# A change to a kernel

A Trainium2 kernel in raw Bass. Each change is traced through the code before it is run; then its result is given, and at the end why.

## The inputs

From the reference program:

~~~python
D_MODEL = 1024
BATCH = 1
SEQ = 512
DEPTH = 2
GRID_W = 64
CTX_LEN = 256
N_MIXERS = 2
N_A_LAYERS = (DEPTH + N_MIXERS - 1) // N_MIXERS
N_B_LAYERS = DEPTH // N_MIXERS
D_RNN = D_MODEL
CONV_W = 4
LRU_BLOCKS = 8
LRU_BLOCK = D_RNN // LRU_BLOCKS
LRU_C = 8.0
MLA_HEADS = 16
QK_NOPE = 64
QK_ROPE = 32
QK_DIM = QK_NOPE + QK_ROPE
V_DIM = 64
Q_LORA = 384
KV_LORA = 256
ROPE_FREQS = QK_ROPE // 4
ROPE_BASE = 10000.0
Q_BLOCK = 128
ATTN_SCALE = QK_DIM ** -0.5
N_EXPERTS = 16
D_EXPERT = 1024
CAPACITY_FACTOR = 2
EPS = 1e-6
kernel_name = "hybrid_rglru_mla_ecmoe_dit"
_drawn_inputs = setup_inputs
def setup_inputs(seed: int = 0) -> dict:
    key = jax.random.key(seed)
    ks = jax.random.split(key, 32)
    f32 = jnp.float32
    nrm = lambda k, shape, s: jax.random.normal(k, shape, f32) * s
    a0 = jax.random.uniform(ks[12], (N_A_LAYERS, 2, D_RNN), f32, 0.9, 0.999)
    return {
        "x": nrm(ks[0], (BATCH, SEQ, D_MODEL), 1.0),
        "c": nrm(ks[1], (BATCH, D_MODEL), 1.0),
        "ctx": nrm(ks[2], (BATCH, CTX_LEN, D_MODEL), 1.0),
        "c_ctx": nrm(ks[3], (D_MODEL,), 1.0),
        "ada_w": nrm(ks[4], (DEPTH, D_MODEL, 6 * D_MODEL), 0.5 * D_MODEL ** -0.5),
        "ada_b": nrm(ks[5], (DEPTH, 6 * D_MODEL), 0.01),
        "norm_mix": 1.0 + nrm(ks[6], (DEPTH, D_MODEL), 0.01),
        "norm_ffn": 1.0 + nrm(ks[7], (DEPTH, D_MODEL), 0.01),
        "norm_final": 1.0 + nrm(ks[8], (D_MODEL,), 0.01),
        "lru_w_in": nrm(ks[9], (N_A_LAYERS, D_MODEL, 2 * D_RNN), D_MODEL ** -0.5),
        "lru_conv_w": nrm(ks[10], (N_A_LAYERS, CONV_W, D_RNN), CONV_W ** -0.5),
        "lru_conv_b": nrm(ks[11], (N_A_LAYERS, D_RNN), 0.01),
        "lru_gate_w": nrm(ks[13], (N_A_LAYERS, 2, 2, LRU_BLOCKS, LRU_BLOCK, LRU_BLOCK), LRU_BLOCK ** -0.5),
        "lru_gate_b": nrm(ks[14], (N_A_LAYERS, 2, 2, D_RNN), 0.01),
        "lru_lambda": jnp.log(a0) - jnp.log1p(-a0),
        "lru_w_out": nrm(ks[15], (N_A_LAYERS, D_RNN, D_MODEL), D_RNN ** -0.5),
        "mla_w_in": nrm(ks[16], (N_B_LAYERS, D_MODEL, Q_LORA + KV_LORA + QK_ROPE), D_MODEL ** -0.5),
        "mla_q_norm": 1.0 + nrm(ks[17], (N_B_LAYERS, Q_LORA), 0.01),
        "mla_kv_norm": 1.0 + nrm(ks[18], (N_B_LAYERS, KV_LORA), 0.01),
        "mla_w_uq": nrm(ks[19], (N_B_LAYERS, Q_LORA, MLA_HEADS * QK_DIM), Q_LORA ** -0.5),
        "mla_w_ukv": nrm(ks[20], (N_B_LAYERS, KV_LORA, MLA_HEADS * (QK_NOPE + V_DIM)), KV_LORA ** -0.5),
        "mla_w_o": nrm(ks[21], (N_B_LAYERS, MLA_HEADS * V_DIM, D_MODEL), (MLA_HEADS * V_DIM) ** -0.5),
        "moe_router": nrm(ks[22], (DEPTH, D_MODEL, N_EXPERTS), D_MODEL ** -0.5),
        "moe_w_up": nrm(ks[23], (DEPTH, N_EXPERTS, D_MODEL, 2 * D_EXPERT), D_MODEL ** -0.5),
        "moe_w_down": nrm(ks[24], (DEPTH, N_EXPERTS, D_EXPERT, D_MODEL), D_EXPERT ** -0.5),
    }
def setup_inputs(seed=0):
    import zlib
    import numpy as np
    out = dict(_drawn_inputs(seed))
    spreads = {}
    factors = {'ctx': 2.748,
     'ada_b': 3.467,
     'norm_mix': 8.0,
     'norm_ffn': 8.0,
     'norm_final': 36.629,
     'lru_conv_b': 5.348,
     'lru_gate_b': 8.0,
     'mla_q_norm': 22.359,
     'mla_kv_norm': 24.216}
    for name, (base, spread) in spreads.items():
        noise = np.random.default_rng([zlib.crc32(name.encode()), seed]).standard_normal(out[name].shape)
        drawn = base * np.exp(spread * noise) if base else spread * noise
        out[name] = __import__('jax').numpy.asarray(drawn.astype(out[name].dtype))
    for name, factor in factors.items():
        out[name] = (out[name] * factor).astype(out[name].dtype)
    return out
~~~

## The kernel

This version passes the check below. Parts that the changes do not touch are left out, as marked.

~~~python
from contextlib import ExitStack
import numpy as np
import concourse.bass as bass
from concourse import mybir
ALU = mybir.AluOpType
ACT = mybir.ActivationFunctionType
F32 = mybir.dt.float32
F32R = mybir.dt.float32r
U32 = mybir.dt.uint32
AX_X = mybir.AxisListType.X
P = 128
RING = 8
BANK = 512
EPS = 1e-6
LRU_C = 8.0
# ... lines 16 to 20 left out
    def step(self, ins):
        self.n = self.n + 1
        ins.then_inc(self.sem, 1)
        self.eng.wait_ge(self.sem, self.n)
def build(nc, x, c, ctx, c_ctx, ada_w, ada_b, norm_mix, norm_ffn, norm_final, lru_w_in, lru_conv_w, lru_conv_b,
          lru_gate_w, lru_gate_b, lru_lambda, lru_w_out, mla_w_in, mla_q_norm, mla_kv_norm, mla_w_uq, mla_w_ukv,
          mla_w_o, moe_router, moe_w_up, moe_w_down, rope, out):
    TL, D = x.shape[1], x.shape[2]
    TC = ctx.shape[1]
    T = TL + TC
    KD = D // P
    TLT, TT = TL // P, T // P
    L, E = moe_router.shape[0], moe_router.shape[2]
    F = moe_w_down.shape[2]
    CAPL, CAPC = 2 * TL // E, 2 * TC // E
# ... lines 36 to 38 left out
    ROPE = mla_w_in.shape[2] - QL - KVL
    H = 16
    NOPE = mla_w_uq.shape[2] // H - ROPE
    QK = NOPE + ROPE
# ... lines 43 to 46 left out
    KQ, KKV = QL // P, KVL // P
    FQ = ROPE // 4
    SCALE = float(QK) ** -0.5
    CONV = lru_conv_w.shape[1]
    MODW = 2 * D
    MZ = QL + KVL + ROPE
# ... lines 53 to 56 left out
    normed = nc.dram_tensor("normed", [T, D], F32).ap()
    NCH = 21
    EARLY = (14, 15, 16, 17, 18, 19, 20)
# ... lines 60 to 68 stand in the diff
            slot_turns[slot] += 1
    blocks = [("u", 0), ("u", 1)]
    for n in range(KD):
# ... lines 72 to 75 left out
    def in_name(p):
        kind, n = blocks[p]
        return ("lru_in", n // 2 + (KD // 2 if kind == "u" else 0))
    SIDE = [(1, 0, 4), (1, 4, 8), (2, 0, 3), (2, 3, 6), (2, 6, 8), (3, 0, 3), (3, 3, 6), (3, 6, 8)]
    plan = [("in", 0), ("in", 1)]
    for n in range(KD):
# ... lines 82 to 90 left out
        if k1 == KD:
            plan.append(("turn", g))
        if n + 2 < KD:
            plan.append(("in", at_block["u", n + 2]))
    def plan_chunk(item):
        return {"in": lambda: in_name(item[1]), "gate": lambda: ("gate", item[2]), "ada": lambda: item, "turn": lambda: None}[item[0]]()
# ... lines 97 to 102 stand in the diff
        if name is not None and name not in place:
            slot = min(range(RING), key=lambda q: free_at[q])
            assert free_at[slot] < i
            chunk(name, slot)
            free_at[slot] = last_use[name]
    for j in range(4):
        slot = min(range(RING), key=lambda q: free_at[q])
        chunk(("lru_out", j), slot)
        free_at[slot] = len(plan) + j
    Y_SLOT = min(range(RING), key=lambda q: free_at[q])
    opened([Y_SLOT])
    free_at[Y_SLOT] = len(plan) + 4 + KD
    for k in range(KD):
        slot = min([q for q in range(RING) if q != Y_SLOT], key=lambda q: free_at[q])
        chunk(("ada", 4, k), slot)
        free_at[slot] = len(plan) + 4 + k
# ... lines 119 to 148 left out
    for slot in range(NCH):
        free_at[slot] = now + (2 if slot < 4 or slot in WO_SLOTS else 0 if slot < RING else 1 if slot in EARLY else 3)
    now += 4
    queue(expert_order(1), range(NCH))
    with ExitStack() as es:
        def sb(name, shape, dt=F32, st=es):
            return st.enter_context(nc.sbuf_tensor("sb_" + name, shape, dt))
        def sem(name):
            return es.enter_context(nc.semaphore(name))
        wide = es.enter_context(nc.psum_tensor("wide", [P, 4, BANK], F32))
        duo = es.enter_context(nc.psum_tensor("duo", [P, 2, BANK], F32))
# ... lines 160 to 169 left out
        pA = sb("pA", [P, 48])
        pB = sb("pB", [P, 96])
        modc = [sb("modc0", [P, 96]), sb("modc1", [P, 96])]
        cols = sb("cols", [P, 14, KD])
# ... lines 174 to 179 left out
        lam = sb("lam", [P, 8, 16])
# ... lines 181 to 186 left out
        st, (rowsA, rowsB) = phase(("rowsA", [P, P], F32), ("rowsB", [P, P], F32))
# ... lines 188 to 244 left out
        st, (xg, xT, sg, sg_c, hid, hid_c, hidT, hidT_c, ye, yc, yd, mod_a, mod_b, gffn, ring_x, modbias, silu_c) = phase(
            ("xg", [P, D], F32), ("xT", [P, KD, CAP[0]], F32), ("sg", [P, BANK], F32), ("sg_c", [P, BANK], F32),
            ("hid", [P, BANK], F32), ("hid_c", [P, BANK], F32), ("hidT", [P, 4, P], F32), ("hidT_c", [P, 4, 2 * CAPC], F32),
            ("ye", [P, D], F32), ("yc", [P, D], F32), ("yd", [P, BANK], F32), ("mod_a", [P, KD, CAP[0]], F32),
            ("mod_b", [P, KD, CAP[0]], F32), ("gffn", [P, D], F32),
            ("ring_x", [P, NCH - RING, 2048], F32), ("modbias", [P, 2, BANK], F32), ("silu_c", [P, KD, 32], F32))
# ... lines 251 to 265 left out
        landed = [sem(f"landed{s}") for s in range(NCH)]
        used = [sem(f"used{s}") for s in range(NCH)]
        s_const, s_parA, s_parB, s_router = [sem(n) for n in ("s_const", "s_parA", "s_parB", "s_router")]
        s_partr, s_pcol, s_silu_c = [sem(n) for n in ("s_partr", "s_pcol", "s_silu_c")]
        s_modev, s_modst, s_modtr, s_modcol = [sem(n) for n in ("s_modev", "s_modst", "s_modtr", "s_modcol")]
        s_bias = [sem("s_bias0"), sem("s_bias1")]
        s_x0 = [sem(f"s_x0{t}") for t in range(TT)]
        s_x = [sem(f"s_x{t}") for t in range(TT)]
        s_rms, s_xn, s_xtr, s_hTa, s_hTd = [sem(n) for n in ("s_rms", "s_xn", "s_xtr", "s_hTa", "s_hTd")]
# ... lines 275 to 309 left out
        s_dve, s_act = sem("s_dve"), sem("s_act")
        s_dloop = sem("s_dloop")
        NCONST = 16
        def ring_at(name):
            return chunk_at(place[name][0])
# ... lines 315 to 318 left out
        B_CONV, B_CB, B_GB, B_LAM = 0, CONV * KD, CONV * KD + KD, CONV * KD + KD + 4 * KD
        B_QN = B_LAM + 2 * KD
        B_KVN = B_QN + KQ
        NB = B_KVN + KKV
# ... lines 323 to 338 left out
        def out_w(lay, k):
            name = ("w_o" if lay else "lru_out", k // 2)
            half = slice((k % 2) * D, (k % 2 + 1) * D)
# ... lines 342 to 368 left out
        def turn_angles(eng, dst, src, n, t, done=None):
# ... lines 370 to 384 left out
        def cq_lo(k, t):
            at = t * KQ + k
# ... lines 387 to 390 left out
        def kv_w(g, k, part):
            cols_ = slice(g * BANK, (g + 1) * BANK)
            slot = place["ukv", k][0]
            at = slice(NOPE * part, NOPE * part + NOPE)
# ... lines 395 to 398 left out
        def mod_bank(i):
            return duo[:, 1, :] if i <= 3 else wide[:, 1, :] if i == 4 else wide[:, 3, :]
# ... lines 401 to 408 left out
        def unit(u):
            (pair, t), hh = divmod(u // 2, TLT), u % 2
            return 2 * pair + hh, t, pair, hh
        def in_weights(p):
            return ring_at(in_name(p)).rearrange("p (k n) -> p k n", k=KD)[:, :, (blocks[p][1] % 2) * P:(blocks[p][1] % 2 + 1) * P]
        def seg(a, i):
            return a[:, 0:TL] if i == 0 else a[:, TL:T]
# ... lines 416 to 427 stand in the diff
            def load(name, slot, before):
                if before >= 1:
                    sp.wait_ge(used[slot], before)
                dst = chunk_at(slot)
# ... lines 432 to 437 stand in the diff
                elif name[0] == "gate":
                    dst = dst.rearrange("p (n j) -> p n j", j=P)
                    src = lru_gate_w[0, name[1]].rearrange("g n k j -> k (g n) j")
                elif name[0] in ("lru_out", "w_o"):
                    dst = dst.rearrange("p (k n) -> p k n", k=2)
                    src = (lru_w_out if name[0] == "lru_out" else mla_w_o)[0]
                    src = src.rearrange("(k p) n -> p k n", p=P)[:, 2 * name[1]:2 * name[1] + 2, :]
                elif name[0] == "mla_in":
                    k0, k1 = MLA_K[name[1]]
                    dst = dst[:, 0:(k1 - k0) * MZ].rearrange("p (k n) -> p k n", n=MZ)
                    src = mla_w_in[0].rearrange("(k p) n -> p k n", p=P)[:, k0:k1, :]
                elif name[0] == "uq":
                    dst, src = dst[:, 0:H * QK], mla_w_uq[0, name[1] * P:(name[1] + 1) * P, :]
                elif name[0] == "ukv":
                    src = mla_w_ukv[0, name[1] * P:(name[1] + 1) * P, :]
                elif name[0] == "up":
                    src = moe_w_up[name[1], name[2], name[3] * P:(name[3] + 1) * P, :]
                elif name[0] == "down":
                    src = moe_w_down[name[1]].rearrange("e (c p r) n -> e c p (r n)", p=P, r=2)[name[2], name[3]]
                sp.dma_start(dst, src).then_inc(landed[slot], 16)
            def load_bias(i):
                lay, g = divmod(i, 3)
                if i == 0:
# ... lines 461 to 467 stand in the diff
            direct = set(range(RING, NCH)) - set(EARLY)
            def left_slot(slot):
                if slot == RING:
                    sp.wait_ge(s_o[1], TLT)
                elif slot == 10:
                    sp.wait_ge(s_nst[1], 16)
                elif slot == 11:
                    sp.wait_ge(s_nst[1], 48)
                    sp.wait_ge(s_xtr, 2 * (N0[3] + 3))
                elif slot == 12:
                    sp.wait_ge(s_nst[1], 64)
                    sp.wait_ge(s_log, LG0[1] + TLT)
            for name, slot, before in chunks:
                if name == ("up", 0, 0, 4):
                    sp.wait_ge(s_gath, 16)
                if name == ("down", 1, 0, 3):
                    sp.wait_ge(s_gath, 16 * E + 16)
                if name == ("uq", 0):
# ... lines 486 to 492 stand in the diff
                    left_slot(slot)
                load(name, slot, before)
                if name == ("ada", 3, 0):
                    for lay in range(L):
                        sp.dma_start(router[:, lay, :, 0:E], moe_router[lay].rearrange("(k p) e -> p k e", p=P)).then_inc(s_router, 16)
            for t in range(TLT):
                if t < 2:
                    sp.wait_ge(s_finp, t + 1)
                else:
                    sp.wait_ge(s_fin, t + 1)
                sp.dma_start(out_d[t * P:(t + 1) * P, :], xo[:, t, :]).then_inc(s_out, 16)
            sp.wait_ge(s_out, 16 * TLT)
        @block.tensor
        def _(pe):
            mm = nc.tensor.matmul
            def arrived(name):
                slot, n, _ = place[name]
                pe.wait_ge(landed[slot], 16 * n)
            def turn(dst, src, plain=False):
                n = src.shape[0]
                if plain:
                    return mm(dst, src, ident[0:n, 0:n], start=True, stop=True)
                return nc.tensor.transpose(dst, src, ident[0:n, 0:n])
            def idle_products(bank, n):
                for _ in range(n):
                    mm(bank[:, 0:P], ident[:], ident[:], start=True, stop=True)
# ... lines 519 to 525 stand in the diff
                    ins = mm(mod_bank(i)[32 * n:32 * n + 32, :], silu_c[:, k, :], w[:, n * BANK:(n + 1) * BANK],
                             start=k == 0, stop=k == KD - 1)
                    if n < len(owed):
# ... lines 529 to 537 stand in the diff
                pe.wait_ge(s_xn, N0[s] + t + 1)
                for half, s_ev in ((0, s_hTa), (1, s_hTd)):
                    if t >= 1:
                        pe.wait_ge(s_ev, N0[s] + t)
                    for k in range(4):
                        f = (4 * half + k) * P
                        ins = turn(turned[:, half, k * P:(k + 1) * P], stages[s]["xn"][:, t, f:f + P])
# ... lines 545 to 548 left out
            pe.wait_ge(s_parA, 64)
            turn(turned[:, 0, 0:48], rowsA[0:48, :]).then_inc(s_partr, 1)
            pe.wait_ge(s_parB, 96)
            turn(wide[:, 3, 0:NB], rowsB[0:NB, :]).then_inc(s_partr, 1)
            pe.wait_ge(s_silu_c, 1)
            pe.wait_ge(s_pcol, 1)
            for k in range(KD):
# ... lines 556 to 564 stand in the diff
                for n, (w, h) in enumerate(((w_hi0, hT_hi), (w_hi0, hT_lo), (w_lo0, hT_hi))):
                    for i in range(2):
                        ins = mm(banks[i], w[:, p % 2, k, :], seg(h[:, k, :], i),
# ... lines 568 to 571 left out
            def first_blocks(last):
                done = [last]
                for k in range(KD):
                    pe.wait_ge(s_hlo, k + 1)
                    for p in range(2):
                        if k == 0:
                            pe.wait_ge(s_wlo, p + 1)
# ... lines 579 to 584 stand in the diff
                    pe.wait_ge(s_sig, p)
                elif p >= 2:
                    kind, n = blocks[p - 2]
# ... lines 588 to 592 left out
            def gates(n, d):
# ... lines 594 to 607 left out
                mm(i_lat, w[:, KD + n, :], seg(xc, 0), start=True, stop=True).then_inc(s_gmm, 1)
# ... lines 609 to 627 left out
            def out_project(lay, s, names):
# ... lines 629 to 652 left out
                def product(t, k0, k1):
# ... lines 654 to 658 left out
                    for k in range(k0, k1):
# ... lines 660 to 664 left out
                        if t == n_t - 1 and k % 2 and k < KD - 1:
                            ins.then_inc(used[place[names[k // 2]][0]], 1)
                    if k1 == KD:
                        ins.then_inc(s_o[lay], 1)
                def logit_products(t):
                    pe.wait_ge(s_hTa, N0[s] + t + 1)
# ... lines 671 to 678 left out
                def turn_logits(t):
# ... lines 680 to 682 left out
                    turn(duo[:, 1, 0:P], logit_parts[:]).then_inc(s_logt, 1)
                first_two()
                product(2, 0, 4)
                turn_tile(s, 0)
# ... lines 687 to 693 stand in the diff
                product(3, 0, KD)
                turn_tile(s, 2)
                logit_products(1)
# ... lines 697 to 748 left out
            def experts(lay):
# ... lines 750 to 760 left out
                def add_rows(p, t, halves=(0, 1)):
                    if t == 0 and halves[0] == 0:
                        pe.wait_ge(s_ylo, p + 1)
                    for n in halves:
# ... lines 765 to 767 left out
                        half = slice(n * BANK, (n + 1) * BANK)
                        mm(wide[:, 2 + n, :], pick[:, t * P:(t + 1) * P], ye_hi[:, half], start=True, stop=False)
                        mm(wide[:, 2 + n, :], pick[:, t * P:(t + 1) * P], ye_lo[:, half], start=False, stop=True).then_inc(s_acc, 1)
                def up(e, first):
# ... lines 772 to 775 left out
                    for group in range(0, KD, KD):
                        for k in range(group, group + KD):
                            arrived(("up", lay, e, k))
                            w = ring_at(("up", lay, e, k))
                            for s in range(2):
                                for n in range(2):
                                    at = (2 * s + n) * BANK
# ... lines 783 to 789 left out
                        if lay == 0:
                            for k in range(group, group + KD):
# ... lines 792 to 795 left out
                                ins.then_inc(used[place["up", lay, e, k][0]], 1)
                def turn_hid(e, parts):
                    banks = duo if lay == 0 and e == 0 else turned
                    pe.wait_ge(s_hid, done + e + 1)
                    if banks is turned:
                        pe.wait_ge(s_xgT, 2 * done + parts)
                    if lay == 0:
                        for kk in range(4):
                            at = 2 * P * (kk // 2) + kk % 2
                            turn(banks[:, 1, kk * P:(kk + 1) * P], hid_c[:, at:at + 2 * P - 1:2])
                    for kk in range(4):
                        at = 2 * P * (kk // 2) + kk % 2
# ... lines 808 to 815 left out
                def down(e):
# ... lines 817 to 822 left out
                    for h in range(2):
                        for c in (2 * h, 2 * h + 1):
# ... lines 825 to 830 left out
                            if lay == 1:
                                ins.then_inc(used[place["down", lay, e, c][0]], 1)
                                if e >= 2 and e % 2 == 0 and e < E - 2:
                                    add_rows(e // 2 - 1, c)
                    if lay == 0:
                        for c in range(4):
                            w = ring_at(("down", lay, e, c)).rearrange("p (r n) -> p r n", r=2)
                            for r in range(2):
                                for n in range(2):
                                    at = (2 * r + n) * CAPC
                                    ins = mm(both[at:at + CAPC, :], hidT_c[:, 2 * (c % 2) + r, c // 2 * CAPC:(c // 2 + 1) * CAPC],
                                             w[:, r, n * BANK:(n + 1) * BANK], start=c == 0, stop=c == 3)
# ... lines 843 to 849 stand in the diff
                    turn_rows(1, None)
                    idle_products(wide[:, 3, :], 8)
                turn_hid(0, 4 if lay == 0 else 2)
# ... lines 853 to 876 left out
            idle_products(duo[:, 0, :], 7)
            for step in range(TT + 1):
                if step < TT:
                    t = step
                    if t >= 2:
# ... lines 882 to 888 stand in the diff
                    for k in range(KD):
                        if t == 0:
                            pe.wait_ge(s_wlo, MLA_W0 + k + 1)
# ... lines 892 to 897 left out
                        if t == TT - 1 and k in (2, 5):
                            ins.then_inc(used[place[("mla_in", k // 3)][0]], 1)
# ... lines 900 to 902 left out
                if step >= 1:
# ... lines 904 to 911 left out
                    for k in range(KKV):
                        ins = turn(duo[:, 1, k * P:(k + 1) * P], cqn[:, t % 2, QL + k * P:QL + (k + 1) * P])
                        if step == TT and k == 0:
                            ins.then_inc(used[place[("mla_in", 2)][0]], 1)
# ... lines 916 to 921 left out
            for g in range(NG):
                def k_project(j):
# ... lines 924 to 928 left out
                    for k in range(KKV):
# ... lines 930 to 933 left out
                        if g == NG - 1 and j == TLT - 2 and k == 0:
                            ins.then_inc(used[place["uq", KQ - 1][0]], 1)
# ... lines 936 to 1047 left out
        def _(act):
# ... lines 1049 to 1058 left out
                x_ready(act, s, t)
                chain.step(fn(stages[s]["xn"][:, t, :], stages[s]["x"][:, t, :], ACT.Square, accum_out=stat[:, 0, t:t + 1]))
                fn(stat[:, 1, t:t + 1], stat[:, 0, t:t + 1], ACT.Sqrt, bias=eps[:, 0:1], scale=1.0 / D).then_inc(s_rms, 1)
# ... lines 1062 to 1073 stand in the diff
            def plain(t):
                act.wait_ge(s_xtr, 2 * t + 1)
                fn(areaL[:, 0:4, t * P:(t + 1) * P], turned[:, 0, :].rearrange("p (k n) -> p k n", k=4), ACT.Copy).then_inc(s_hTa, 1)
# ... lines 1077 to 1081 left out
            def in_hi(p):
                slot, n, _ = place[in_name(p)]
                act.wait_ge(landed[slot], 16 * n)
                if p >= 2:
                    act.wait_ge(s_z, p - 1)
# ... lines 1087 to 1098 stand in the diff
                chain.step(ins)
                fn(seg(areaL[:, k, :], 1), seg(areaL[:, k, :], 1), ACT.Identity,
                   bias=cols[:, 8, k:k + 1], scale=cols[:, 1, k:k + 1]).then_inc(s_hhi, 1)
# ... lines 1102 to 1111 left out
            act.wait_ge(s_pcol, 2)
            centre(0)
            in_hi(2)
            for n in range(KD):
# ... lines 1116 to 1131 left out
                act.wait_ge(s_pcol, 4)
                for d in range(2):
                    u, at = 2 * n + d, d * KD + n
# ... lines 1135 to 1137 left out
                    fn(SQ[:, u % 2, :], RT[:, u % 3, :], ACT.Exp, scale=lam[:, 5, at:at + 1]).then_inc(s_tanh, 1)
                for d in range(2):
                    u, at = 2 * n + d, d * KD + n
# ... lines 1141 to 1219 left out
            def experts(lay):
                M = CAP[lay]
                done = lay * E
                def silu(e):
                    slot, _, n = place["up", lay, e, KD - 1]
                    act.wait_ge(used[slot], n)
# ... lines 1226 to 1235 left out
                def output_rows(e):
                    slot, _, n = place["down", lay, e, 3]
                    act.wait_ge(used[slot], n)
# ... lines 1239 to 1266 left out
                hidden(E - 1)
                if lay == 0:
                    output_rows(E - 2)
# ... lines 1270 to 1276 stand in the diff
                act.wait_ge(landed[slot], 16 * n)
                fn(hi, w, ACT.Copy).then_inc(s_whi, 1)
            def mla_rows(t):
                modulate(2, t)
                h, hi, _ = mla_lhs(t)
                act.wait_ge(s_hTa, N0[2] + t + 1)
                act.wait_ge(s_hTd, N0[2] + t + 1)
                fn(hi, h, ACT.Copy).then_inc(s_hhi, 1)
            def query_weights_hi(g, k):
                if g == 0:
                    slot, n, _ = place["uq", k]
                    act.wait_ge(landed[slot], 16 * n)
# ... lines 1289 to 1292 left out
            def key_value_weights_hi(g, k):
                if g == 0:
                    slot, n, _ = place["ukv", k]
                    act.wait_ge(landed[slot], 16 * n)
# ... lines 1297 to 1406 left out
        def _(dve):
# ... lines 1408 to 1410 left out
            def mark(s_, n):
                v.memset(marks[:, marked[0]:marked[0] + 1], 1.0).then_inc(s_, n)
                marked[0] += 1
# ... lines 1414 to 1425 left out
            def ada_read(i):
                name = ("ada", i, KD - 1)
                dve.wait_ge(used[place[name][0]], place[name][2])
                dve.wait_ge(s_bias[i % 2], 32 * (i // 2 + 1))
                v.tensor_tensor(modbias[:, i % 2, :], mod_bank(i), modbias[:, i % 2, :], ALU.add).then_inc(s_modev, 1)
            def columns(a, scale, shift, gain):
                chain.step(v.scalar_tensor_tensor(cols[:, a, :], scale, 1.0, gain, ALU.add, ALU.mult))
# ... lines 1433 to 1446 stand in the diff
                    for v_ in range(1 if s == 3 else 2):
                        at = v_ * 48 + (3 * KD if is_ffn else 0)
                        columns(2 * s + v_, mc[:, at + KD:at + 2 * KD], mc[:, at:at + KD], gain)
                mark(s_modcol, 1)
            dve.wait_ge(s_const, NCONST)
            dve.wait_ge(s_partr, 1)
            v.tensor_copy(pA[:], turned[:, 0, 0:48]).then_inc(s_pcol, 1)
            dve.wait_ge(s_pcol, 1)
# ... lines 1455 to 1495 stand in the diff
                v.tensor_tensor(hT_lo[:, k, :], areaL[:, k, :], hT_hi[:, k, :].bitcast(F32), ALU.subtract).then_inc(s_hlo, 1)
            def convolve(n):
                b = 2 * (at_block["u", n] % 2)
                xc, u = XC[:, n % 2, :], [wide[:, b, :], wide[:, b + 1, 0:TC]]
                tap = lambda j: pB[:, B_CONV + j * KD + n:B_CONV + j * KD + n + 1]
# ... lines 1501 to 1510 left out
            def scans(n, d):
# ... lines 1512 to 1515 left out
                if d == 0:
                    chain.step(v.tensor_tensor_scan(h[:, TL:T], a[:, TL:T], x_in[:, TL:T], 0.0, ALU.mult, ALU.add))
                    chain.step(v.tensor_tensor_scan(h[:, 0:TL], a[:, 0:TL], x_in[:, 0:TL], h[:, T - 1:T], ALU.mult, ALU.add))
                else:
# ... lines 1520 to 1525 stand in the diff
                if n + 1 < KD:
                    convolve(n + 1)
# ... lines 1528 to 1533 left out
                for d in range(2):
                    u = 2 * n + d
                    dve.wait_ge(s_tanh, u + 1)
                    v.scalar_tensor_tensor(XT[:, u % 3, :], SQ[:, u % 2, :], 1.0, XT[:, u % 3, :], ALU.add, ALU.mult).then_inc(s_v, 1)
# ... lines 1538 to 1560 left out
            def residual(lay, s, t):
# ... lines 1562 to 1570 left out
                v.tensor_tensor(stages[s]["x"][:, t, :], stages[s]["x"][:, t, :], o, ALU.add).then_inc(s_x1, 1)
# ... lines 1572 to 1578 left out
            def added(i, t, n, bank):
                half = slice(n * BANK, (n + 1) * BANK)
# ... lines 1581 to 1612 left out
            def sort_round(r, rows):
                at = slice(8 * r, 8 * r + 8)
# ... lines 1615 to 1655 left out
            def experts(lay):
# ... lines 1657 to 1680 left out
                def output_rows(e):
# ... lines 1682 to 1685 left out
                    if lay == 1:
                        own = slice(e % 2 * CAPL, (e % 2 + 1) * CAPL)
                        for n in (1, 0):
                            src, half = slice(n * CAPL, (n + 1) * CAPL), slice(n * BANK, (n + 1) * BANK)
# ... lines 1690 to 1874 left out
            for g in range(NG):
                def q_tile(g, t):
# ... lines 1877 to 1884 left out
                    for o, (_, a_, b_, op) in enumerate(rest):
                        for pair in range(2):
                            heads = slice(2 * pair, 2 * pair + 2)
                            half = q_tok[:, pair, 1:3, 0:ROPE].rearrange("p b (a h f) -> p b a h f", a=2, h=2)[:, :, :, o, :]
# ... lines 1889 to 1976 left out
        def _(pool):
# ... lines 1978 to 1991 left out
            g_.memset(silu_c[:], 0.0).then_inc(s_const, 1)
# ... lines 1993 to 1996 left out
            g_.memset(modbias[:], 0.0).then_inc(s_const, 1)
# ... lines 1998 to 2000 left out
            for dst, src in (
                (rowsB[B_CONV:B_CB], lru_conv_w.rearrange("a w (k q) -> (a w k) q", q=P)),
                (rowsB[B_CB:B_GB], lru_conv_b.rearrange("a (k q) -> (a k) q", q=P)),
                (rowsB[B_GB:B_LAM], lru_gate_b.rearrange("a d g (k q) -> (a d g k) q", q=P)),
                (rowsB[B_LAM:B_QN], lru_lambda.rearrange("a d (k q) -> (a d k) q", q=P)),
                (rowsB[B_QN:B_KVN], mla_q_norm.rearrange("a (k q) -> (a k) q", q=P)),
                (rowsB[B_KVN:NB], mla_kv_norm.rearrange("a (k q) -> (a k) q", q=P)),
            ):
# ... lines 2009 to 2015 stand in the diff
                pool.wait_ge(s_modst, 32 * (i + 1))
            for i in range(4):
                mod_store(i)
            pool.wait_ge(s_z, 2 * KD)
            for t in range(TT):
                src = x_d[t * P:(t + 1) * P, :] if t < TLT else ctx_d[(t - TLT) * P:(t - TLT + 1) * P, :]
                pool.dma_start(stages[1]["x"][:, t, :], src).then_inc(s_x[t], 16)
            for v_ in range(2):
                pool.dma_start(gmix[:, v_, :], mods[0, v_:v_ + 1, 2 * D:3 * D].to_broadcast([P, D])).then_inc(s_bcast[0], 16)
# ... lines 2025 to 2039 left out
            def experts(lay):
# ... lines 2041 to 2043 left out
                def gains():
                    for v_, lo, hi in ((0, 0, CAPL), (1, CAPL, M)):
                        pool.dma_start(gffn[lo:hi, :], mods[0, v_:v_ + 1, 5 * D:6 * D].to_broadcast([hi - lo, D])).then_inc(s_scat, 16)
# ... lines 2047 to 2125 left out
~~~

## The check

Each version is built for the chip and then run in the instruction-level simulator with its race detector on. The run must end, and the outputs must be finite and agree with the reference within bounds. A version can fail by a data race, a semaphore race, a deadlock, NaN or inf, wrong values, a read of memory that it has not written, or a refusal by the build. The simulator fills memory that was never written with NaN and refuses most reads of bytes that still belong to an earlier tile. The race detector takes semaphore waits and drains, with what follows from them, as order. Queue order serves between TensorE's matmuls and transposes, except in the row-tile case below; on another engine it does not order a compute instruction's write after an earlier compute instruction's read, whatever the distance. It also counts as data races, when nothing orders them, two engines on one PSUM bank and 32-partition quadrant, reads included; two matmuls from different row tiles of one tiling mode into one bank and quadrant; and two Pool instructions in which different Q7 cores both read or both write the same 16 partitions, the cores being counted from each operand's start partition. A wait on an engine's compute instruction covers its earlier compute instructions. Most reads of SBUF or PSUM bytes last written under another tensor's name are refused, padding included.

## Change 1, to the kernel above

~~~diff
--- before.py
+++ after.py
@@ -60,9 +60,10 @@
     chunks, slot_loads, slot_turns = [], [0] * NCH, [0] * NCH
     place = {}
     def chunk(name, slot):
-        place[name] = (slot, slot_loads[slot] + 1, slot_turns[slot] + 1)
+        parts = 2 if name[0:2] == ("ada", 0) else 1
+        place[name] = (slot, slot_loads[slot] + parts, slot_turns[slot] + 1)
         chunks.append((name, slot, slot_turns[slot]))
-        slot_loads[slot] += 1
+        slot_loads[slot] += parts
         slot_turns[slot] += 1
     def opened(slots):
         for slot in slots:
@@ -97,6 +98,9 @@
     last_use = {plan_chunk(item): i for i, item in enumerate(plan)}
     free_at = [k - KD for k in range(RING)]
     for k in range(KD):
+        if k == KD // 2:
+            chunk(in_name(0), 0)
+            free_at[0] = last_use[in_name(0)]
         chunk(("ada", 0, k), k)
     for i, item in enumerate(plan):
         name = plan_chunk(item)
@@ -416,12 +420,6 @@
         block = es.enter_context(nc.Block())
         @block.sync
         def _(sp):
-            for dst, src in (
-                (rowsA[0:8], c.rearrange("b (k q) -> (b k) q", q=P)), (rowsA[8:16], c_ctx.rearrange("(k q) -> k q", q=P)),
-                (rowsA[16:32], norm_mix.rearrange("l (k q) -> (l k) q", q=P)),
-                (rowsA[32:48], norm_ffn.rearrange("l (k q) -> (l k) q", q=P)),
-            ):
-                sp.dma_start(dst, src).then_inc(s_parA, 16)
             for t in range(TT):
                 src = x_d[t * P:(t + 1) * P, :] if t < TLT else ctx_d[(t - TLT) * P:(t - TLT + 1) * P, :]
                 sp.dma_start(stages[0]["x"][:, t, :], src).then_inc(s_x0[t], 16)
@@ -432,6 +430,12 @@
                 if name[0] == "ada":
                     lay, g = divmod(name[1], 3)
                     src = ada_w[lay, name[2] * P:(name[2] + 1) * P, g * MODW:(g + 1) * MODW]
+                    if name[1] == 0:
+                        h, j = divmod(name[2], KD // 2)
+                        for q in range(2):
+                            src = ada_w[0, (2 * j + q) * P:(2 * j + q + 1) * P, 0:MODW].rearrange("p (s h c) -> h p s c", s=2, h=2)[h]
+                            sp.dma_start(dst[:, q * D:(q + 1) * D].rearrange("p (s c) -> p s c", s=2), src).then_inc(landed[slot], 16)
+                        return
                 elif name[0] == "lru_in":
                     dst = dst.rearrange("p (k n) -> p k n", k=KD)
                     src = lru_w_in[0].rearrange("(k p) n -> p k n", p=P)[:, :, name[1] * 256:(name[1] + 1) * 256]
@@ -461,7 +465,7 @@
                     sp.wait_ge(s_const, NCONST)
                 if i >= 2:
                     sp.wait_ge(s_modst, 32 * (i - 1))
-                    sp.wait_ge(s_modtr, i - 1)
+                    sp.wait_ge(s_modtr, i)
                 for v_ in range(2):
                     sp.dma_start(modbias[v_:P:32, i % 2, :],
                                  ada_b[lay, g * MODW:(g + 1) * MODW].rearrange("(n f) -> n f", f=BANK)).then_inc(s_bias[i % 2], 16)
@@ -486,7 +490,7 @@
                     sp.wait_ge(s_scat, 32 + 16 * E)
                     for t in range(TT):
                         sp.dma_start(x_b[:, t, :], stream[t * P:(t + 1) * P, :]).then_inc(s_x0[t], 16)
-                if name[0] == "ada" and name[2] == KD - 1:
+                if name[0] == "ada" and name[2] == (KD - 1 if name[1] else 2):
                     load_bias(name[1])
                 if name[0] in ("up", "down") and name[1] == 1 and slot in direct:
                     direct.remove(slot)
@@ -519,7 +523,7 @@
             def ada_chunk(i, k, *owed):
                 owed = [d for d in owed if d is not None]
                 if i >= 1 and k == 0:
-                    pe.wait_ge(s_modcol, i)
+                    pe.wait_ge(s_modcol, i + 1)
                 arrived(("ada", i, k))
                 w = ring_at(("ada", i, k))
                 for n in range(4):
@@ -529,9 +533,26 @@
                         ins.then_inc(owed[n], 1)
                 ins.then_inc(used[place[("ada", i, k)][0]], 1)
             def turn_mods(i):
-                pe.wait_ge(s_modev, i + 1)
+                pe.wait_ge(s_modev, i + 2)
                 for j in range(4):
                     ins = turn(mod_bank(i)[:, j * P:(j + 1) * P], modbias[:, i % 2, j * P:(j + 1) * P])
+                ins.then_inc(s_modtr, 1)
+            def first_mods(k):
+                h, j = divmod(k, KD // 2)
+                arrived(("ada", 0, k))
+                w = ring_at(("ada", 0, k)).rearrange("p (q s c) -> p q s c", q=2, s=2)
+                for q in range(2):
+                    for i in range(2):
+                        n = 2 * i + h
+                        ins = mm(mod_bank(0)[32 * n:32 * n + 32, :], silu_c[:, 2 * j + q, :], w[:, q, i, :],
+                                 start=j == 0 and q == 0, stop=j == KD // 2 - 1 and q == 1)
+                ins.then_inc(used[place[("ada", 0, k)][0]], 1)
+            def turn_first_mods(h):
+                pe.wait_ge(s_modev, h + 1)
+                if h:
+                    pe.wait_ge(s_modcol, h)
+                for j in range(4):
+                    ins = turn(duo[:, 0, j * P:(j + 1) * P], modbias[:, 0, j * P:(j + 1) * P])
                 ins.then_inc(s_modtr, 1)
             def turn_tile(s, t, *owed):
                 owed = list(owed)
@@ -556,9 +577,11 @@
                 if k < TT // 2:
                     turn_tile(0, 2 * k)
                     turn_tile(0, 2 * k + 1)
-                ada_chunk(0, k)
-            turn_mods(0)
-            idle_products(duo[:, 0, :], 12)
+                if k < 4:
+                    first_mods(k)
+            turn_first_mods(0)
+            first_mods(4)
+            first_mods(5)
             pe.wait_ge(s_pcol, 2)
             def in_products(p, k, done):
                 banks = in_banks(p)
@@ -579,6 +602,10 @@
                         ins = in_products(p, k, done if p else [])
                         if k == KD - 1:
                             ins.then_inc(s_z, 1)
+                    if k < 2:
+                        first_mods(6 + k)
+                    if k == 2:
+                        turn_first_mods(1)
             def in_project(p, *done):
                 done = [d for d in done if d is not None]
                 if p == 2 * KD - 1:
@@ -687,7 +714,7 @@
                 product(2, 4, KD)
                 turn_tile(s, 1)
                 if lay == 0:
-                    pe.wait_ge(s_modcol, 4)
+                    pe.wait_ge(s_modcol, 5)
                 else:
                     pe.wait_ge(s_OT, 2 * NG + 2)
                 logit_products(0)
@@ -843,7 +870,7 @@
                             ins.then_inc(used[place["down", lay, e, c][0]], 1)
                 turn_rows(0, None)
                 if lay == 0:
-                    pe.wait_ge(s_modcol, 5)
+                    pe.wait_ge(s_modcol, 6)
                 idle_products(wide[:, 3, :], 9 if lay == 0 else 6)
                 up(0, True)
                 if lay == 0:
@@ -882,7 +909,7 @@
                         pe.wait_ge(s_cqn, t - 1)
                     else:
                         pe.wait_ge(s_ye[0], E + 1)
-                        pe.wait_ge(s_modcol, 6)
+                        pe.wait_ge(s_modcol, 7)
                     pe.wait_ge(s_hlo, MLA_L0 + t + 1)
                     b = 2 * (t % 2)
                     _, lhs_hi, lhs_lo = mla_lhs(t)
@@ -1062,12 +1089,18 @@
             def modulate(s, t):
                 a = 2 * s + (0 if t < TLT else 1)
                 if t == 0:
-                    act.wait_ge(s_modcol, (1, 3, 4, 6)[s])
+                    act.wait_ge(s_modcol, (2, 4, 5, 7)[s])
                 act.wait_ge(s_xtr, 2 * (N0[s] + t) + 1)
                 for k in range(4):
                     ins = fn(stages[s]["hT"][:, k, hT_at(s, t)], turned[:, 0, k * P:(k + 1) * P], ACT.Identity,
                              bias=cols[:, 7 + a, k:k + 1], scale=cols[:, a, k:k + 1])
                 ins.then_inc(s_hTa, 1)
+            for dst, src in (
+                (rowsA[0:8], c.rearrange("b (k q) -> (b k) q", q=P)), (rowsA[8:16], c_ctx.rearrange("(k q) -> k q", q=P)),
+                (rowsA[16:32], norm_mix.rearrange("l (k q) -> (l k) q", q=P)),
+                (rowsA[32:48], norm_ffn.rearrange("l (k q) -> (l k) q", q=P)),
+            ):
+                act.dma_start(dst, src).then_inc(s_parA, 16)
             act.wait_ge(s_const, NCONST)
             act.wait_ge(s_pcol, 1)
             fn(silu_c[:, :, 0:2].rearrange("p k v -> p v k"), pA[:, 0:16].rearrange("p (v k) -> p v k", v=2), ACT.Silu).then_inc(s_silu_c, 1)
@@ -1087,12 +1120,15 @@
                 fn(w_hi0[:, p % 2], in_weights(p), ACT.Copy).then_inc(s_whi, 1)
             act.wait_ge(s_pcol, 3)
             fn(lam[:, 1, :], lam[:, 0, :], ACT.Exp, scale=-1.0).then_inc(s_silu_c, 1)
+            act.wait_ge(s_hTa, TT)
             act.wait_ge(s_hTd, TT)
             for k in range(KD):
                 if k == 0:
                     in_hi(0)
                     in_hi(1)
                     act.wait_ge(s_modcol, 1)
+                if k == KD // 2:
+                    act.wait_ge(s_modcol, 2)
                 for i in range(2):
                     ins = fn(seg(hT_hi[:, k, :], i), seg(areaL[:, k, :], i), ACT.Identity,
                              bias=cols[:, 7 + i, k:k + 1], scale=cols[:, i, k:k + 1])
@@ -1270,7 +1306,7 @@
                     output_rows(E - 1)
             norm_and_logits(0)
             experts(0)
-            act.wait_ge(s_modev, 6)
+            act.wait_ge(s_modev, 7)
             for k in range(KD):
                 w, hi, _ = mla_w(k)
                 slot, n, _ = place["mla_in", [j for j, (a, b) in enumerate(MLA_K) if a <= k < b][0]]
@@ -1433,14 +1469,14 @@
                 chain.step(v.tensor_copy(cols[:, 7 + a, :], shift))
             def mod_columns(i):
                 lay, g = divmod(i, 3)
-                dve.wait_ge(s_modtr, i + 1)
+                dve.wait_ge(s_modtr, i + 2)
                 mc = modc[lay]
                 for v_ in range(2):
                     at = v_ * 48 + 16 * g
                     chain.step(v.tensor_copy(
                         mc[:, at:at + 16].rearrange("p (n j) -> p n j", n=4),
                         mod_bank(i).rearrange("p (j n w) -> p n j w", j=4, n=4)[:, :, :, v_]))
-                s = {0: 0, 2: 1, 3: 2, 5: 3}.get(i)
+                s = {2: 1, 3: 2, 5: 3}.get(i)
                 if s is not None:
                     is_ffn = s % 2
                     gain = pA[:, 16 + 16 * is_ffn + lay * KD:16 + 16 * is_ffn + (lay + 1) * KD]
@@ -1455,41 +1491,53 @@
             def plain(t):
                 dve.wait_ge(s_xtr, 2 * t + 2)
                 v.tensor_copy(areaL[:, 4:8, t * P:(t + 1) * P], turned[:, 1, :].rearrange("p (k n) -> p k n", k=4)).then_inc(s_hTd, 1)
+            lm = pB[:, B_LAM:B_LAM + 16]
             for t in range(TT + 1):
                 if t < TT:
                     normed_tile(0, t)
                 if t >= 1:
                     plain(t - 1)
-            dve.wait_ge(s_partr, 2)
-            v.tensor_copy(pB[:, 0:NB], wide[:, 3, 0:NB]).then_inc(s_pcol, 1)
-            dve.wait_ge(s_pcol, 2)
-            lm = pB[:, B_LAM:B_LAM + 16]
-            chain.step(v.tensor_scalar(lam[:, 4, :], lm, -1.0, None, ALU.mult))
-            v.tensor_tensor(lam[:, 0, :], lm, lam[:, 4, :], ALU.max).then_inc(s_pcol, 1)
-            dve.wait_ge(s_silu_c, 2)
-            e_, s_, s2, acc = lam[:, 1, :], lam[:, 5, :], lam[:, 6, :], lam[:, 7, :]
-            chain.step(v.tensor_scalar(acc, e_, 2.0, None, ALU.add))
-            chain.step(v.reciprocal(s2, acc))
-            chain.step(v.tensor_tensor(s_, e_, s2, ALU.mult))
-            chain.step(v.tensor_tensor(s2, s_, s_, ALU.mult))
-            chain.step(v.tensor_scalar(acc, s2, 2.0 / 17, 2.0 / 15, ALU.mult, ALU.add))
-            for odd in (13, 11, 9, 7, 5, 3, 1):
-                chain.step(v.tensor_tensor(acc, acc, s2, ALU.mult))
-                chain.step(v.tensor_scalar(acc, acc, 2.0 / odd, None, ALU.add))
-            chain.step(v.tensor_tensor(acc, acc, s_, ALU.mult))
-            chain.step(v.scalar_tensor_tensor(acc, lam[:, 4, :], 0.0, acc, ALU.max, ALU.add))
-            v.tensor_scalar(lam[:, 2, :], acc, -LRU_C, None, ALU.mult)
-            v.tensor_scalar(lam[:, 5, :], acc, -2.0 * LRU_C, None, ALU.mult)
-            v.tensor_scalar(lam[:, 3, :], acc, LRU_C, None, ALU.mult).then_inc(s_pcol, 1)
+                if t == 3:
+                    dve.wait_ge(s_partr, 2)
+                    v.tensor_copy(pB[:, 0:NB], wide[:, 3, 0:NB]).then_inc(s_pcol, 1)
+                    dve.wait_ge(s_pcol, 2)
+                    chain.step(v.tensor_scalar(lam[:, 4, :], lm, -1.0, None, ALU.mult))
+                    v.tensor_tensor(lam[:, 0, :], lm, lam[:, 4, :], ALU.max).then_inc(s_pcol, 1)
+            def read_first_mods(h):
+                name = ("ada", 0, 4 * h + 3)
+                dve.wait_ge(used[place[name][0]], place[name][2])
+                dve.wait_ge(s_bias[0], 32)
+                for i in range(2):
+                    n = slice(32 * (2 * i + h), 32 * (2 * i + h) + 32)
+                    ins = v.tensor_tensor(modbias[n, 0, :], mod_bank(0)[n, :], modbias[n, 0, :], ALU.add)
+                ins.then_inc(s_modev, 1)
+            def first_columns(h):
+                dve.wait_ge(s_modtr, h + 1)
+                half = slice(4 * h, 4 * h + 4)
+                for v_ in range(2):
+                    at = v_ * 48
+                    chain.step(v.tensor_copy(
+                        modc[0][:, at:at + 16].rearrange("p (s h j) -> p h s j", s=2, h=2)[:, h],
+                        duo[:, 0, :].rearrange("p (j s h w) -> p h s j w", j=4, s=2, h=2)[:, h, :, :, v_]))
+                for v_ in range(2):
+                    at = v_ * 48 + 4 * h
+                    v.tensor_copy(cols[:, 7 + v_, half], modc[0][:, at:at + 4])
+                    ins = v.scalar_tensor_tensor(cols[:, v_, half], modc[0][:, at + KD:at + KD + 4], 1.0, pA[:, 16 + 4 * h:20 + 4 * h],
+                                                 ALU.add, ALU.mult)
+                chain.step(ins)
+                mark(s_modcol, 1)
             def in_lo(p):
                 dve.wait_ge(s_whi, p + 1)
                 v.tensor_tensor(w_lo0[:, p % 2], in_weights(p), w_hi0[:, p % 2].bitcast(F32), ALU.subtract).then_inc(s_wlo, 1)
-            ada_read(0)
-            mod_columns(0)
+            read_first_mods(0)
+            first_columns(0)
             in_lo(0)
             in_lo(1)
             dve.wait_ge(s_hTa, TT)
             for k in range(KD):
+                if k == KD // 2:
+                    read_first_mods(1)
+                    first_columns(1)
                 dve.wait_ge(s_hhi, k + 1)
                 chain.step(v.tensor_scalar(seg(areaL[:, k, :], 0), seg(areaL[:, k, :], 0), cols[:, 0, k:k + 1], cols[:, 7, k:k + 1],
                                            ALU.mult, ALU.add))
@@ -1520,6 +1568,21 @@
                     back = lambda ap, i: seg(ap, i)[:, ::-1]
                     chain.step(v.tensor_tensor_scan(back(h, 1), back(a, 1), back(x_in, 1), 0.0, ALU.mult, ALU.add))
                     chain.step(v.tensor_tensor_scan(back(h, 0), back(a, 0), back(x_in, 0), h[:, TL:TL + 1], ALU.mult, ALU.add))
+            dve.wait_ge(s_silu_c, 2)
+            e_, s_, s2, acc = lam[:, 1, :], lam[:, 5, :], lam[:, 6, :], lam[:, 7, :]
+            chain.step(v.tensor_scalar(acc, e_, 2.0, None, ALU.add))
+            chain.step(v.reciprocal(s2, acc))
+            chain.step(v.tensor_tensor(s_, e_, s2, ALU.mult))
+            chain.step(v.tensor_tensor(s2, s_, s_, ALU.mult))
+            chain.step(v.tensor_scalar(acc, s2, 2.0 / 17, 2.0 / 15, ALU.mult, ALU.add))
+            for odd in (13, 11, 9, 7, 5, 3, 1):
+                chain.step(v.tensor_tensor(acc, acc, s2, ALU.mult))
+                chain.step(v.tensor_scalar(acc, acc, 2.0 / odd, None, ALU.add))
+            chain.step(v.tensor_tensor(acc, acc, s_, ALU.mult))
+            chain.step(v.scalar_tensor_tensor(acc, lam[:, 4, :], 0.0, acc, ALU.max, ALU.add))
+            v.tensor_scalar(lam[:, 2, :], acc, -LRU_C, None, ALU.mult)
+            v.tensor_scalar(lam[:, 5, :], acc, -2.0 * LRU_C, None, ALU.mult)
+            v.tensor_scalar(lam[:, 3, :], acc, LRU_C, None, ALU.mult).then_inc(s_pcol, 1)
             convolve(0)
             in_lo(2)
             for n in range(KD):
@@ -2009,7 +2072,7 @@
                 pool.dma_start(dst, src).then_inc(s_parB, 16)
             def mod_store(i):
                 lay, g = divmod(i, 3)
-                pool.wait_ge(s_modev, i + 1)
+                pool.wait_ge(s_modev, i + 2)
                 for v_ in range(2):
                     pool.dma_start(mods[lay, v_, g * MODW:(g + 1) * MODW].rearrange("(n f) -> n f", f=BANK),
                                    modbias[v_:P:32, i % 2, :]).then_inc(s_modst, 16)
~~~

### Trace

1. The hunks in order.
 - `chunk`: an ("ada",0,k) chunk counts two loads, one turn.
 - Planning: `in_name(0)` goes into slot 0 between ada chunks 3 and 4.
 - SP: the four rowsA DMAs (s_parA) leave, and move to ACT.
 - `load`: ada group 0 is two DMAs of column halves.
 - `load_bias`: s_modtr threshold becomes i; bias 0 is issued at chunk 2.
 - PE: `ada_chunk` waits s_modcol i+1, `turn_mods` waits s_modev i+2; new `first_mods`, `turn_first_mods` (duo banks 1 and 0); idle products leave.
 - `first_blocks`: chunks 6 and 7 and the second turn are interleaved.
 - Thresholds of s_modcol, s_modev, s_modtr rise by one on PE, ACT, DVE, Pool.
 - ACT: waits on s_hTa TT, and s_modcol 2 at k=4.
 - DVE: pB copy and first lam steps move to t==3; `read_first_mods`, `first_columns` are new; the lam series moves to just before `convolve(0)`.

2. Load layout. For k=5, h=1, j=1: q=0,1 takes K rows of tiles 2 and 3. The source view "p (s h c) -> h p s c" has c=512, and [h] leaves [128,2,512]; the destination half is 1024 wide split as s=2, c=512. Column s*1024+h*512+c is n*512+c with n=2s+h. `first_mods` views the slot as (q s c), uses `silu_c[:, 2*j+q, :]` and n=2*i+h. Over j=0..3 all eight K tiles enter each n. Layout agrees.

3. Counts on landed. Ada (0,0): place (0,2,1), so `arrived` waits 32, which two DMAs of 16 give. `in_name(0)` then has place (0,3,2), before=1; SP waits used[0]>=1, and `in_hi(0)` waits 48. Can the third DMA help meet the 32? It is issued only after `first_mods(0)` has finished, which itself waited 32. No.

4. Slot plan. `free_at[0]` was -8, the minimum, so the old planner also gave slot 0 to `in_name(0)`. Items 0 and 1 both map to ("lru_in",4) and are skipped by `name not in place`. The next new name still gets slot 1 at -7. Allocation is unchanged, only queue order differs.

5. Does SP stall in a cycle? Its order is ada 0..3 (bias 0 before the load of chunk 2), in_name(0) after used[0]>=1, ada 4..7. used[0] needs `first_mods(0)`, which needs s_silu_c 1, from ACT after s_const and s_pcol 1, from DVE after s_partr 1, from PE after s_parA 64. Those four DMAs are now first on ACT, ahead of its waits, and none needs SP. The stall ends.

6. PSUM accumulation. Half 0 writes quadrants 0 and 2 of duo[:,1], half 1 quadrants 1 and 3. `start` is set only at j==0 and q==0. The Trainium skill's PSUM page limits a start's clearing to the written quadrants of the bank, so half 1 leaves half 0 alone; half 0 has been read by then anyway.

7. Half 0 handoff. DVE waits used[slot of chunk 3]>=1 and s_bias[0]>=32, adds quadrants 0 and 2 into modbias, and raises s_modev to 1 on the second add, covering the first. Each add has one PSUM and one SBUF input at the same start partition. PE waits 1, then transposes all 128 rows into duo[:,0]. Rows 32..63 and 96..127 hold bias or memset zeros; the bias DMA follows s_const. Nothing unwritten is read.

8. Column decode. A transposed column is j*128+32*(2s+h)+v. The view (j s h w) with w=32 picks [p,s,j]; the target view (s h j) puts it at s*8+h*4+j. Shift is modc[at:at+4], at=v_*48+4h, scale is KD further, gain pA[16+4h:20+4h], matching the former pA[16:24]. Both copies into modc are stepped before cols are computed. The final `chain.step(ins)` covers the unstepped copies before `mark`.

9. Half 1 on the PE. After half 0's turn PE runs chunks 4 and 5, products k=0, chunk 6, products k=1, chunk 7, products k=2, second turn. The last waits s_modev 2. DVE reaches `read_first_mods(1)` at its k=4, after s_hhi 1..4 and s_hlo 1..4. ACT gives s_hhi 1..4 on s_modcol 1 alone and then waits s_modcol 2. PE's k=2 needs s_hlo 3 only. So: hlo 4, chunk 7, s_modev 2, s_modtr 2, s_modcol 2, then ACT continues at k=4. DVE does `first_columns(1)` before waiting s_hhi 5. No cycle.

10. Bank conflicts. While DVE reads duo[:,0] for half 0, PE works on duo[:,1]. `turn_first_mods(1)` waits s_modcol 1 before rewriting duo[:,0]. DVE's read of duo[:,1] for half 1 comes after chunk 7, and PE's next duo write waits s_modev 2. The blocks in hand sit in wide, as `convolve` shows. Later duo users follow s_hlo 5, which DVE raises after `first_columns(1)`.

11. modbias overwrite. DVE's half 1 adds follow PE's read through s_modtr 1. `mod_store(0)` waits s_modev 2, both halves. Bias 2 waits s_modst 32 and s_modtr 2, both turns of group 0. For i=5 it waits s_modtr 5: two plus groups 1..3. Right.

12. Totals. s_modev, s_modtr and s_modcol each end at 2+5=7. `modulate` uses (2,4,5,7) for groups 0, 2, 3, 5 as +2; PE's 5, 6, 7 and ACT's s_modev 7 agree. A use in an omitted line cannot be checked.

13. cols and areaL. ACT at k<4 reads cols 0..3 while DVE writes columns 4..7: separate bytes, and s_modcol 2 guards k=4. The new s_hTa wait orders ACT's reads after its own `plain` writes; s_hTd covers DVE's. DVE's in-place update follows s_hhi.

14. Moved pB and lam. At t==3 DVE waits s_partr 2; PE emits that before any `turn_tile`, so it holds up nothing. PE's first use of wide[:,3] afterwards still follows `pe.wait_ge(s_pcol, 2)`. ACT's Exp waits s_pcol 3; the series waits s_silu_c 2; s_pcol 4 is raised before `convolve(0)`. Before its s_pcol 4 wait ACT has long issued the Exp, so no ring closes. `convolve` reads pB after DVE's own wait on s_pcol 2.

15. One extra `mark` uses one more column of marks. The width of marks stands in an omitted line, so it stays open without being a finding.

16. Weighing. No printed line shows a fault. The riskiest access is the second transpose into duo[:,0], closed by `pe.wait_ge(s_modcol, h)`; the interleaved halves are closed by DVE's k==4 placement after s_hlo 4. What remains is unseen: the width of marks and any omitted threshold. The forecast is a pass.

Verdict before the run: it passes the check (chance of passing: 85 in 100).

### Result

The version passed the check. It also gave the right result on a Trainium2 chip.

## Why change 1 passed

A near version failed with a data race:

~~~text
RaceCondition: Single-core race (core 0)
READ(sb_areaL) without proper synchronization with prior op WRITE(sb_areaL) which is Activation instruction #23, but this READ is only synchronized with Activation instructions through #22.
Prior Instruction I-9200 : ACT Activation wait:S[s_xtr]>=11 out=[dt.float32@sb_areaL_set+640:[[6144, 128], [768, 4], [1, 128]]] in=[dt.float32@turned_set:[[1024, 128], [1, 512]], 0, 1, 0] func=ActivationFunctionType.Copy  update:S[s_hTa]++1
[cut]
~~~

From that version to this one:

~~~diff
--- before.py
+++ after.py
@@ -1121,4 +1121,5 @@
             act.wait_ge(s_pcol, 3)
             fn(lam[:, 1, :], lam[:, 0, :], ACT.Exp, scale=-1.0).then_inc(s_silu_c, 1)
+            act.wait_ge(s_hTa, TT)
             act.wait_ge(s_hTd, TT)
             for k in range(KD):
~~~

The weak point is ACT reading its own last writes. `plain(5)` writes columns 640 to 767 of `areaL[:, 0:4, ...]`, and the k loop then reads `seg(areaL[:, k, :], i)`. The added `act.wait_ge(s_hTa, TT)` waits for 6, the increment on that very copy.

The near version lacks only that line. Its message names I-9200, which waits `s_xtr` >= 11, so t = 5. The read is not named; likely it is the k = 0 ACT read of segment 1 (columns 512 to 767). `act.wait_ge(s_hTd, TT)` reaches only earlier copies: DVE's sixth copy follows PE's `turn_tile(0, 5)`, which waits `s_hTa` for 5. That fits "through #22".

Before the change the order came indirectly. DVE waited `s_silu_c` 2, raised by ACT's Exp after all six `plain` copies, before `mod_columns(0)` raised `s_modcol` to 1, which ACT waits for before the reads. Moving the lam series down to just before `convolve(0)` took that wait out of the path.

The deciding rule, from the message and the check, is that ACT queue order does not count as order for this read. The Trainium skill's VectorE page likewise does not accept same-engine program order for a read after a write. The near version on a chip: not run.

The trace in hindsight. Step 13 decided it: the new `s_hTa` wait orders ACT's reads after its own `plain` writes. It did not say why the wait became necessary. Step 14 covered the moved series but left out that its old `dve.wait_ge(s_silu_c, 2)` also covered `plain(5)`, and step 16 ranked the transpose into `duo[:, 0]` as riskiest instead. Step 12's unseen thresholds, step 15's width of `marks` and step 10's placing of the blocks in `wide` rested partly on left-out lines; the pass settles them for the simulator run, and the chip run gave the right result.

To carry over. When a block holding a wait moves later, list every earlier write that wait covered through other engines, including the waiting-for engine's own writes that it reads back, and check that a remaining wait reaches the last one.
